# A change to a kernel

A Trainium2 kernel in Tile. Each change is traced through the code before it is run; then its result is given, and at the end why.

## The inputs

From the reference program:

~~~python
D_MODEL = 1024
BATCH = 1
SEQ = 1024
DEPTH = 1
RET_HEADS = 4
RET_DK = 256
RET_DV = 512
RET_CHUNK = 128
RET_QK_W = RET_HEADS * RET_DK
RET_V_W = RET_HEADS * RET_DV
ATT_GROUPS = ((128, 1), (512, 4), (2048, 16))
N_ATT_GROUPS = len(ATT_GROUPS)
ATT_HEADS_PER_GROUP = 4
ATT_HEAD_DIM = 128
ATT_GROUP_W = ATT_HEADS_PER_GROUP * ATT_HEAD_DIM
N_ATT_HEADS = N_ATT_GROUPS * ATT_HEADS_PER_GROUP
REL_BUCKETS = 32
REL_MAX_DIST = 2048
D_FF = 4 * D_MODEL
N_BRANCHES = 2
RMS_EPS = 1e-6
GN_EPS = 1e-5
ROPE_BASE = 10000.0
IN_SIZES = ([RET_QK_W, RET_QK_W, RET_V_W, RET_V_W]
            + [ATT_GROUP_W] * (3 * N_ATT_GROUPS)
            + [D_MODEL] * N_BRANCHES)
IN_COLS = sum(IN_SIZES)
IN_OFFSETS = [sum(IN_SIZES[:i + 1]) for i in range(len(IN_SIZES) - 1)]
kernel_name = "hybrid_retention_dilated_attn_block"
_drawn_inputs = setup_inputs
def setup_inputs(seed: int = 0) -> dict:
    key = jax.random.key(seed)
    ks = jax.random.split(key, 18)
    nrm = jax.random.normal
    f32 = jnp.float32
    return {
        "x": nrm(ks[0], (BATCH, SEQ, D_MODEL), f32),
        "c": nrm(ks[1], (BATCH, D_MODEL), f32),
        "w_ada": nrm(ks[2], (DEPTH, D_MODEL, 6 * D_MODEL), f32) * D_MODEL ** -0.5,
        "b_ada": nrm(ks[3], (DEPTH, 6 * D_MODEL), f32) * 0.02,
        "norm1_g": 1.0 + 0.02 * nrm(ks[4], (DEPTH, D_MODEL), f32),
        "w_in": nrm(ks[5], (DEPTH, D_MODEL, IN_COLS), f32) * D_MODEL ** -0.5,
        "rel_bias": nrm(ks[6], (REL_BUCKETS, N_ATT_HEADS), f32) * 0.5,
        "ret_gn_g": 1.0 + 0.02 * nrm(ks[7], (DEPTH, RET_V_W), f32),
        "ret_gn_b": 0.02 * nrm(ks[8], (DEPTH, RET_V_W), f32),
        "w_ret_out": nrm(ks[9], (DEPTH, RET_V_W, D_MODEL), f32) * RET_V_W ** -0.5,
        "w_att_out": nrm(ks[10], (DEPTH, ATT_GROUP_W, D_MODEL), f32) * ATT_GROUP_W ** -0.5,
        "w_o": nrm(ks[11], (DEPTH, D_MODEL, D_MODEL), f32) * D_MODEL ** -0.5,
        "norm2_g": 1.0 + 0.02 * nrm(ks[12], (DEPTH, D_MODEL), f32),
        "w_ff1": nrm(ks[13], (DEPTH, D_MODEL, D_FF), f32) * D_MODEL ** -0.5,
        "w_ff2": nrm(ks[14], (DEPTH, D_FF, D_MODEL), f32) * D_FF ** -0.5,
        "norm_f_g": 1.0 + 0.02 * nrm(ks[15], (D_MODEL,), f32),
    }
def setup_inputs(seed=0):
    import zlib
    import numpy as np
    out = dict(_drawn_inputs(seed))
    spreads = {}
    factors = {'norm1_g': 5.291,
     'ret_gn_g': 21.418,
     'ret_gn_b': 21.525,
     'norm2_g': 13.749,
     'norm_f_g': 21.063,
     'rel_bias': 14.762}
    for name, (base, spread) in spreads.items():
        noise = np.random.default_rng([zlib.crc32(name.encode()), seed]).standard_normal(out[name].shape)
        drawn = base * np.exp(spread * noise) if base else spread * noise
        out[name] = __import__('jax').numpy.asarray(drawn.astype(out[name].dtype))
    for name, factor in factors.items():
        out[name] = (out[name] * factor).astype(out[name].dtype)
    return out
~~~

## The kernel

This version passes the check below. Parts that the changes do not touch are left out, as marked.

~~~python
import math
from contextlib import ExitStack
import numpy as np
import concourse.bass as bass
import concourse.tile as tile
from concourse import mybir
from concourse._compat import with_exitstack
F32 = mybir.dt.float32
F32R = mybir.dt.float32r
AF = mybir.ActivationFunctionType
ALU = mybir.AluOpType
AX = mybir.AxisListType
P = 128
D = 1024
S = 1024
NK = D // P
H = 4
C = 128
NC = S // C
DV = 512
DFF = 4096
NEG = -1e30
RMS_EPS = 1e-6
GN_EPS = 1e-5
QSCALE = 128 ** -0.5
GROUPS = ((128, 1), (512, 4), (2048, 16))
GAMMA = [1.0 - 2.0 ** (-5.0 - h) for h in range(H)]
CS_ID = 0
CS_KDEC = 128
CS_QD = 132
CS_QD2 = 136
CS_ONE = 140
CS_MH = 141
CS_W = 149
VC_N1 = 0
VC_N2 = 8
VC_NF = 16
VC_BADA = 24
VC_GNG = 72
VC_GNB = 88
VC_W = 104
class Steps:
    def __init__(self, nc, pool, depth):
        self.nc, self.pool, self.depth = nc, pool, depth
        self.steps = []
        self.gate = None
    def mark(self):
        self.gate = sum(len(loads) for loads, _, _ in self.steps)
    def add(self, body, loads=(), manual=False):
        self.steps.append((list(loads), body, manual))
    def run(self, pre):
# ... lines 52 to 55 left out
        def issue(hold=None):
            state["hold"] = hold or state["hold"]
            while state["issued"] < min(state["hold"], state["used"] + self.depth):
                i = state["issued"]
                raw = self.pool.tile([P, 1024], F32, tag="raw", name=f"raw{i}")
                src = flat[i][0]
                nc.sync.dma_start(raw if len(src.shape) == 2 else raw.rearrange("p (a b) -> p a b", a=src.shape[1]), src)
                raws[i] = raw
                state["issued"] += 1
        results = [[] for _ in self.steps]
        def weights_of(s):
            return sum(getattr(p, "weight", False) for _, p in self.steps[s][0])
        def prepare(s, room, only=False):
# ... lines 69 to 71 left out
            while len(results[s]) < len(loads):
# ... lines 73 to 83 left out
                issue()
        pre(issue, lambda room: prepare(0, room), self.gate, len(flat))
        for s, (loads, body, manual) in enumerate(self.steps):
            prepare(s, len(loads))
            mine = weights_of(s)
            args = [r for r in results[s] if r is not None]
            if manual:
                body(lambda room=3 - mine: prepare(s + 1, room), *args)
            else:
                room = 3 - max(mine, 1)
# ... lines 94 to 102 left out
def block_kernel(ctx, tc, io, stop=None, dbg=None):
    nc = tc.nc
    ctx.enter_context(tc.manual_schedule())
    def fv(t):
        return t.bitcast(F32)
    dram = ctx.enter_context(tc.tile_pool(name="dram", bufs=1, space=bass.MemoryType.DRAM))
    cst = ctx.enter_context(tc.tile_pool(name="cst", bufs=1))
    wraw = ctx.enter_context(tc.tile_pool(name="wraw", bufs=3))
    whl = ctx.enter_context(tc.tile_pool(name="whl", bufs=3))
    ps_ctx = ExitStack()
    PS = {"p": ps_ctx.enter_context(tc.tile_pool(name="psum", bufs=2, space=bass.MemoryType.PSUM))}
    def ps_mm(name):
        return PS["p"].tile([P, 2, 512], F32, tag="mm", bufs=2, name=name)
    def ps_s(name, shape=(P, 512)):
        return PS["p"].tile(list(shape), F32, tag="s", bufs=PS.get("n", 4), name=name)
    def single_banks():
        ps_ctx.close()
        PS["p"] = ctx.enter_context(tc.tile_pool(name="psum1", bufs=8, space=bass.MemoryType.PSUM, reuse_waits="tile"))
        PS["n"] = 8
    vec = cst.tile([P, VC_W], F32, name="vec")
    ct = cst.tile([P, CS_W], F32, name="ct")
    mods = cst.tile([P, 48], F32, name="mods")
    a1 = cst.tile([P, NK], F32, name="a1")
    a2 = cst.tile([P, NK], F32, name="a2")
    dsh = cst.tile([P, NK // 2], F32, name="dsh")
    ident = ct[:, CS_ID:CS_ID + P]
    ones = ct[:, CS_ONE:CS_ONE + 1]
    mhalf = ct[:, CS_MH:CS_MH + 8]
    SH1, SC1, G1, SH2, SC2, G2 = (8 * i for i in range(6))
    steps = Steps(nc, wraw, 3)
    def split_w(raw):
        hi = whl.tile([P, 1024], F32R, tag="wh", name=raw.name + "h")
        lo = whl.tile([P, 1024], F32R, tag="wl", name=raw.name + "l")
        nc.scalar.copy(hi, raw)
        nc.vector.tensor_sub(lo, raw, fv(hi))
        return hi, lo
    split_w.weight = True
    def mm3(outs, w, xs, first, last, skip=False):
        wh, wl = w
        for o, (xh, xl) in zip(outs, xs):
            nc.tensor.matmul(o, wl, xh, start=first, stop=False, skip_group_check=skip)
        for o, (xh, xl) in zip(outs, xs):
            nc.tensor.matmul(o, wh, xl, start=False, stop=False, skip_group_check=skip)
        for o, (xh, xl) in zip(outs, xs):
            nc.tensor.matmul(o, wh, xh, start=False, stop=last, skip_group_check=skip)
    def wk(w, k):
        return w[0][:, k * P:(k + 1) * P], w[1][:, k * P:(k + 1) * P]
    r0 = ExitStack()
    right0 = r0.enter_context(tc.tile_pool(name="right0", bufs=1, side="right"))
    cb = right0.tile([P, 1024], F32, name="cb")
    hpool_ctx = ExitStack()
    hpool = hpool_ctx.enter_context(tc.tile_pool(name="hpool", bufs=1))
    hh = [hpool.tile([P, S], F32R, name=f"hh{k}") for k in range(NK)]
    hl = [hpool.tile([P, S], F32R, name=f"hl{k}") for k in range(NK)]
    def halves(h, l):
        return [(h[:, :512], l[:, :512]), (h[:, 512:], l[:, 512:])]
    hx = [halves(hh[k], hl[k]) for k in range(NK)]
    decay = right0.tile([P, H * C], F32, name="decay")
    cs = right0.tile([P, 2, S], F32, name="cossin")
    st_ctx = ExitStack()
    spool = st_ctx.enter_context(tc.tile_pool(name="spool", bufs=1))
    xt = [spool.tile([P, S], F32, name=f"xt{k}") for k in range(NK)]
    rb1 = spool.tile([P, S], F32, name="rb1")
    bias_d = [[dram.tile([P, 384], F32, name=f"biasd{g}_{a}") for a in range(4)] for g in range(3)]
    early = []
    def early_mod():
        i = len(early)
        if i < 16:
            t = spool.tile([P, 1024], F32, tag="em", bufs=9, name=f"em{i}")
            nc.sync.dma_start(t, io["w_ada"][(SC1, SH1)[i % 2] + i // 2])
            early.append(t)
    def rstd_rows(acc, name, pool):
        nb = acc.shape[1] // P
        ss = ps_s(name + "ss")
        for b in range(nb):
            nc.tensor.matmul(ss[:, b:b + 1], acc[:, b * P:(b + 1) * P], ones, start=True, stop=True)
        rs = pool.tile([P, 8], F32, tag="rs", bufs=2, name=name + "rs")
        nc.vector.tensor_scalar(rs[:, :nb], ss[:, :nb], 1.0 / D, RMS_EPS, op0=ALU.mult, op1=ALU.add)
        nc.gpsimd.tensor_tensor(rs[:, :nb], rs[:, :nb], mhalf[:, :nb], op=ALU.pow)
        return rs
    def rstd_bcast(rs, b0, nb, name):
        rb = ps_s(name + "rb")
        for b in range(nb):
            nc.tensor.matmul(rb[:, b * P:(b + 1) * P], rs[:, b0 + b:b0 + b + 1].to_broadcast([P, P]),
                             ident, start=True, stop=True)
        return rb[:, :nb * P]
    bs1 = spool.tile([P, NK], F32, name="bs1")
    rel = spool.tile([P, 12], F32, name="rel")
    onehot = spool.tile([P, 3 * 384], F32, name="onehot")
    rows = spool.tile([P, 12, 384], F32, name="rows")
    crow = spool.tile([P, S], F32, tag="sq", bufs=2, name="crow")[:1]
    orow = spool.tile([P, S], F32, tag="sq", bufs=2, name="orow")[:1, :P]
    acc1 = spool.tile([P, S], F32, name="acc1")
    first = {}
    def startup(issue, prepare, n_gate, n_loads):
        first["release"] = lambda: issue(n_gate)
        first["release all"] = lambda: issue(n_loads)
        nc.vector.memset(rel, 0.0)
        nc.vector.memset(rel[32:33], 1.0)
# ... lines 202 to 224 left out
        for k in range(NK):
            for j in ((slice(0, S),) if k < NK - 1 else (slice(0, 512), slice(512, S))):
                if k == 0:
                    nc.scalar.activation(acc1, xt[k], AF.Square)
                else:
                    sq = spool.tile([P, S], F32, tag="sq", bufs=2, name=f"sq{k}")
# ... lines 231 to 236 left out
            for i in products:
                bias_row(i)
        rs = [rstd_rows(acc1[:, j * 512:(j + 1) * 512], f"n1{j}", spool) for j in range(2)]
        bias_copy(9)
        prepare(1)
# ... lines 242 to 245 left out
        for j in range(2):
            nc.scalar.copy(rb1[:, j * 512:(j + 1) * 512], rstd_bcast(rs[j], 0, 4, f"n1{j}"))
        for i in (10, 11):
            bias_row(i)
        h1_scale(0)
        first["low"]()
        h1_low(0)
        mod1_sum(1)
    def bias_row(i):
        first[i] = ps_s(f"pb{i}")
        nc.tensor.matmul(first[i][:, :384], rel[:, i:i + 1].to_broadcast([P, P]),
                         onehot[:, (i // 4) * 384:(i // 4 + 1) * 384], start=True, stop=True)
    def bias_copy(i):
        nc.scalar.copy(rows[:, i, :], first.pop(i)[:, :384])
    def mod1_mul(k):
        for i in (SC1 + k, SH1 + k) if k < NK else ():
            t = early[2 * k + (i < SC1)]
            if k == 0 or i >= SC1 and k not in (3, 5, 7):
                nc.vector.scalar_tensor_tensor(t, t, 1.0, cb, op0=ALU.mult, op1=ALU.mult, accum_out=mods[:, i:i + 1])
            else:
                nc.gpsimd.tensor_mul(t, t, cb)
                first["sum", k] = first.get(("sum", k), []) + [(t, i)]
    def mod1_sum(k, n=2):
        while n > 0 and first.get(("sum", k)):
            n -= 1
            t, i = first["sum", k].pop(0)
            nc.scalar.activation(t, t, AF.Identity, accum_out=mods[:, i:i + 1])
    def mod1(k):
        mod1_mul(k)
        mod1_sum(k)
    def mod_prep(i):
        def prep(raw):
            nc.vector.scalar_tensor_tensor(raw, raw, 1.0, cb, op0=ALU.mult, op1=ALU.mult,
                                           accum_out=mods[:, i:i + 1])
            nc.vector.tensor_add(mods[:, i:i + 1], mods[:, i:i + 1], vec[:, VC_BADA + i:VC_BADA + i + 1])
        return prep
    def mod_load(i):
        return io["w_ada"][i], mod_prep(i)
    def h1_scale(k):
        sh = mods[:, SH1 + k:SH1 + k + 1]
        nc.vector.tensor_add(sh, sh, vec[:, VC_BADA + SH1 + k:VC_BADA + SH1 + k + 1])
        nc.vector.scalar_tensor_tensor(a1[:, k:k + 1], mods[:, SC1 + k:SC1 + k + 1], bs1[:, k:k + 1],
                                       vec[:, VC_N1 + k:VC_N1 + k + 1], op0=ALU.add, op1=ALU.mult)
        t = xt[k]
        nc.vector.scalar_tensor_tensor(t, t, a1[:, k:k + 1], rb1, op0=ALU.mult, op1=ALU.mult)
        nc.scalar.activation(hh[k], t, AF.Identity, bias=sh)
    def h1_low(k):
        nc.vector.scalar_tensor_tensor(hl[k], xt[k], mods[:, SH1 + k:SH1 + k + 1], fv(hh[k]),
                                       op0=ALU.add, op1=ALU.subtract)
    def proj_mm(ps, w, ks=range(NK)):
        outs = ps if isinstance(ps, list) else [ps[:, 0, :], ps[:, 1, :]]
        for k in ks:
            mm3(outs, wk(w, k), hx[k], k == 0, k == NK - 1)
    def proj_gen(ps, w):
        for k in range(NK):
            proj_mm(ps, w, [k])
            yield
    def at(gen, n, call):
        for i, _ in enumerate(gen):
            if i == n:
                call()
            yield
    def drain(gen):
        for _ in gen:
            pass
    def weave(main, n, fill, m, lag=0, rest=True):
        done = 0
        for i, _ in enumerate(main):
            while i >= lag and done * (n - lag) < (i + 1 - lag) * m:
                next(fill, None)
                done += 1
        if rest:
            drain(fill)
    ret_ctx = ExitStack()
    R = {}
    def open_ret():
        st_ctx.close()
        R["p"] = ret_ctx.enter_context(tc.tile_pool(name="ret", bufs=1, reuse_waits="tile"))
        R["state"] = R["p"].tile([P, 2, DV], F32, name="state")
        R["sh"] = R["p"].tile([P, 2, DV], F32R, name="stateh")
        R["sl"] = R["p"].tile([P, 2, DV], F32R, name="statel")
    def etile(name, dt=F32):
        return R["p"].tile([P, 1024], dt, tag="E", bufs=8, name=name)
    def vtile(name, dt=F32):
        return R["p"].tile([P, 1024], dt, tag="V", bufs=8, name=name)
    u_d = [dram.tile([P, S], F32, name=f"u{i}") for i in range(16)]
    hd = {}
    def new_head(h):
        hd.clear()
        hd["qk"] = R["p"].tile([P, 4, S], F32, tag="qk", name=f"qk{h}")
    def flat(ps):
        return ps.rearrange("p a b -> p (a b)")
    def rot1(h, i, ps, t=slice(0, S)):
        qk = hd["qk"]
        v = flat(ps) if t == slice(0, S) else ps
        nc.vector.tensor_mul(qk[:, 2 * i, t], v, cs[:, 0, t])
        nc.vector.tensor_mul(qk[:, 2 * i + 1, t], v, cs[:, 1, t])
    def rot2(h, i, ps):
        qk = hd["qk"]
        t3, t4 = vtile(f"t3_{h}{i}"), vtile(f"t4_{h}{i}")
        nc.vector.tensor_mul(t3, flat(ps), cs[:, 1, :])
        nc.vector.tensor_mul(t4, flat(ps), cs[:, 0, :])
        nc.gpsimd.tensor_sub(qk[:, 2 * i, :], qk[:, 2 * i, :], t3)
        nc.gpsimd.tensor_add(qk[:, 2 * i + 1, :], qk[:, 2 * i + 1, :], t4)
    def wv_prep(raw):
        hi, lo = etile(raw.name + "vh", F32R), etile(raw.name + "vl", F32R)
        nc.scalar.copy(hi, raw)
        nc.vector.tensor_sub(lo, raw, fv(hi))
        return hi, lo
    def jit_qk(h, c):
        p = R["p"]
        src = hd["qk"][:, :, c * C:(c + 1) * C]
        t = p.tile([P, 2, 4, C], F32R, tag="j", bufs=2, name=f"j{h}{c}")
        nc.scalar.copy(t[:, 0], src)
        nc.gpsimd.tensor_sub(t[:, 1], src, fv(t[:, 0]))
        hd["j", c] = t
    def s_kt(h, c):
# ... lines 363 to 374 left out
        sm = p.tile([P, C], F32, tag="sm", bufs=1, name=f"sm{h}{c}")
        smh = p.tile([P, C], F32R, tag="smh", bufs=2, name=f"smh{h}{c}")
        sml = p.tile([P, C], F32R, tag="sml", bufs=2, name=f"sml{h}{c}")
# ... lines 378 to 383 left out
        if pk is not None:
            kd = ct[:, CS_KDEC + h:CS_KDEC + h + 1]
            kh = p.tile([P, 2, P], F32R, tag="kh", bufs=1, name=f"kh{h}{c}")
            kl = p.tile([P, 2, P], F32R, tag="kl", bufs=1, name=f"kl{h}{c}")
# ... lines 388 to 390 left out
    def v_mm(ps, wv, c):
        tok = slice(c * C, (c + 1) * C)
        for k in range(NK):
            w = wv[k // 2]
            ws = slice((k % 2) * 512, (k % 2) * 512 + 512)
            nc.tensor.matmul(ps, hl[k][:, tok], w[0][:, ws], start=k == 0, stop=False)
            nc.tensor.matmul(ps, hh[k][:, tok], w[1][:, ws], start=False, stop=False)
            nc.tensor.matmul(ps, hh[k][:, tok], w[0][:, ws], start=False, stop=k == NK - 1)
# ... lines 399 to 416 left out
    def on_T(h, c):
        po = ps_s(f"oT{h}{c}", (P, 4, P))
        on = hd["o", c]
        for e in range(4):
            nc.tensor.transpose(po[:, e, :], on[:, e * P:(e + 1) * P], ident)
        for e in range(4):
            nc.scalar.copy(hd["on"][e][:, c * C:(c + 1) * C], po[:, e, :])
    def u_final(h):
        for e in range(4):
            i = h * 4 + e
            t = hd["on"][e]
            nc.scalar.activation(t, t, AF.Identity, scale=vec[:, VC_GNG + i:VC_GNG + i + 1],
                                 bias=vec[:, VC_GNB + i:VC_GNB + i + 1])
            (nc.gpsimd if e % 2 == 0 else nc.vector).tensor_mul(t, t, hd["srg"][e])
            nc.sync.dma_start(u_d[i], t)
    def chunk(h, c, ahead, w=None):
# ... lines 433 to 473 left out
        bn = p.tile([P, 6], F32, tag="bn", bufs=2, name=f"bn{h}{c}")
        ba = p.tile([P, 2], F32, tag="ba", bufs=2, name=f"ba{h}{c}")
        gr = p.tile([P, 1], F32, tag="gr", bufs=2, name=f"gr{h}{c}")
# ... lines 477 to 481 left out
        on = p.tile([P, DV], F32, tag="on", bufs=1, name=f"onm{h}{c}")
# ... lines 483 to 486 left out
    def head_tail(h):
        on_T(h, NC - 1)
        u_final(h)
    def wsplit(ap):
        return ap, split_w
# ... lines 492 to 534 left out
    def early_split(raw):
        hi = whl.tile([P, 1024], F32R, tag="wh", name=raw.name + "h")
        lo = whl.tile([P, 1024], F32R, tag="wl", name=raw.name + "l")
        nc.scalar.copy(hi, raw)
        first["w"] = hi, lo
        first["low"] = lambda: nc.vector.tensor_sub(lo, raw, fv(hi))
        return hi, lo
    early_split.weight = True
    def step_third(w):
        open_ret()
        new_head(0)
        rot1(0, 0, first["ps"][0])
        rot2(0, 0, first["ps"][1])
        for j, ps in enumerate(first["ps"][2]):
            rot1(0, 1, ps, slice(512 * j, 512 * j + 512))
# ... lines 550 to 552 left out
        def body(w):
            ps = ps_mm(f"qkp{h}{which}{i}")
            if which == 0 and i == 0:
                proj_mm(ps, w, range(0, 4))
                on_T(h - 1, NC - 1)
                proj_mm(ps, w, range(4, 8))
                u_final(h - 1)
                new_head(h)
            else:
                proj_mm(ps, w)
            (rot1, rot2)[i](h, which, ps)
# ... lines 564 to 566 left out
    def run_v(h):
        def body(*ws):
            v_proj(h, ws)
        return body
    va_d = [dram.tile([S, 512], F32, name=f"vad{g}") for g in range(3)]
    def att_v(g):
        def body(*ws):
            for c in range(NC):
                ps = ps_s(f"av{g}{c}")
                v_mm(ps, ws, c)
                if c % 2 == 0:
                    t = vtile(f"av{g}{c}")
                o = t[:, DV * (c % 2):DV * (c % 2) + DV]
                nc.scalar.copy(o, ps)
                nc.sync.dma_start(va_d[g][c * C:(c + 1) * C], o)
        return body
# ... lines 583 to 596 left out
    A = {}
    att_ctx = ExitStack()
    right_ctx = ExitStack()
    def open_att():
        ret_ctx.close()
        r0.close()
        A["r1"] = right_ctx.enter_context(tc.tile_pool(name="right1", bufs=1, side="right", reuse_waits="tile"))
        A["p"] = att_ctx.enter_context(tc.tile_pool(name="att", bufs=1, reuse_waits="tile"))
    def ring(name, dt=F32R):
        return A["p"].tile([P, 1024], dt, tag="ring", bufs=8, name=name)
    GW = (1920, 1536, 1024)
    def pslice(g, t, blk):
        if g == 0:
            return (t[:, 0:128], 1) if blk == 0 else (t[:, 128 + 256 * (blk - 1):128 + 256 * blk], 2)
        if g == 1:
            r, n = blk // 2, blk % 2
            return (t[:, 384 * r:384 * r + 128], 1) if n == 0 else (t[:, 384 * r + 128:384 * r + 384], 2)
        return t[:, 128 * blk:128 * (blk + 1)], 1
    def tok(g, blk):
        return slice(128 * blk, 128 * blk + 128)
    def keys(g, blk):
        if g == 0 and blk > 0 or g == 1 and blk % 2 == 1:
            return slice(128 * (blk - 1), 128 * (blk + 1))
        return tok(g, blk)
    def by_blocks(ps, g):
        v = flat(ps)
        if g == 1:
            return v.rearrange("p (n i r) -> p r n i", n=2, r=4)
        if g == 2:
            return v.rearrange("p (i r) -> p r i", r=8)
        return v
    def shaped(t, g):
        if g == 1:
            return t.rearrange("p (r n i) -> p r n i", r=4, n=2)
        if g == 2:
            return t.rearrange("p (r i) -> p r i", r=8)
        return t
    SB = {
# ... lines 635 to 638 left out
    def bias_load(pair):
        bt = A["p"].tile([P, 1280], F32, tag="bias", name=f"bias{pair}")
# ... lines 641 to 652 left out
    def bias_of(g, a, full):
        bt = A["bias"]
        if g < 2:
            b = bt[:, 512 * g + 256 * a:512 * g + 256 * a + 256]
            return b if full else b[:, 128:256]
        return bt[:, 1024 + 128 * a:1024 + 128 * a + 128]
    def att_q(pair, g, a, w, ps, is_q):
        t = "q" if is_q else "k"
        hi, lo = ring(f"{t}h{pair}{g}{a}"), ring(f"{t}l{pair}{g}{a}")
        src, h_, l_ = by_blocks(ps, g), shaped(hi, g), shaped(lo, g)
        if is_q:
            nc.scalar.mul(h_, src, QSCALE)
            nc.vector.scalar_tensor_tensor(l_, src, QSCALE, fv(h_), op0=ALU.mult, op1=ALU.subtract)
        else:
            nc.scalar.copy(h_, src)
            nc.vector.tensor_sub(l_, src, fv(h_))
        A[t, g, a] = (hi, lo)
    def scores_gen(pair, g, a):
        p = A["p"]
        (qh, ql), (kh, kl) = A["q", g, a], A["k", g, a]
        t = p.tile([P, GW[g]], F32, tag=f"P{g}", bufs=2, name=f"P{pair}{g}{a}")
# ... lines 674 to 701 left out
    def scores_end(pair, g, a):
# ... lines 703 to 713 left out
        ng = p.tile([P, 8], F32, tag="ng", bufs=2, name=f"ng{pair}{g}{a}")
# ... lines 715 to 718 left out
    def v_rows(pair, g, j):
        t = va_d[g]
        if g == 0:
            o, ap = 512 * j, [[512, P], [128 * 512, 4], [1, 256]]
        elif g == 1:
            o, ap = 512 * j, [[4 * 512, P], [512, 4], [1, 256]]
        else:
            o, ap = 4 * j, [[8 * 512, P], [512, 4], [1, 256]]
        return bass.AP(tensor=t.tensor, offset=t.offset + 512 * o + 256 * pair, ap=ap)
    def v_prep(pair, g, j):
        def prep(raw):
            if g == 0:
                hi, lo = (A["r1"].tile([P, S], F32R, tag="att", bufs=8, name=f"{n}{pair}{g}{j}") for n in ("vh", "vl"))
            else:
                hi, lo = ring(f"vh{pair}{g}{j}"), ring(f"vl{pair}{g}{j}")
            nc.scalar.copy(hi, raw)
            nc.vector.tensor_sub(lo, raw, fv(hi))
            A["v", g, j] = (hi, lo)
        return prep
    def vblk(g, blk, a, i):
        j, b = (blk % 2, blk // 2) if g == 1 else (blk // 4, blk % 4)
        t = A["v", g, j][i]
        o = b * 256 + a * 128
        return t[:, o:o + 128]
    def natural(t, g, x):
        if g == 0:
            ap = [[x, P], [P * x, 8], [1, x]]
        elif g == 1:
            ap = [[4 * x, P], [x, 4], [512 * x, 2], [1, x]]
        else:
            ap = [[8 * x, P], [x, 8], [1, x]]
        return bass.AP(tensor=t.tensor, offset=t.offset, ap=ap)
    def blocks(t, g):
        return t.rearrange("p (r n) x -> p r n x", n=2) if g == 1 else t
    def stats_out(pair, g):
        if g == 1:
            A["stn"] = A["p"].tile([P, 3, 8, 4], F32, tag="stn", name=f"stn{pair}")
        d = dram.tile([S, 4], F32, name=f"std{pair}{g}")
        nc.sync.dma_start(natural(d, g, 4), blocks(A["st"][:, g], g))
        nc.sync.dma_start(A["stn"][:, g], natural(d, 0, 4))
    def weights(pair):
        p, st = A["p"], A["st"]
        stn = [st[:, 0], A["stn"][:, 1], A["stn"][:, 2]]
        mx = p.tile([P, 8, 2], F32, tag="mx", name=f"mx{pair}")
        wt = p.tile([P, 3, 8, 2], F32, tag="wt", name=f"wt{pair}")
        pr = p.tile([P, 3, 8, 2], F32, tag="pr", name=f"pr{pair}")
        sm = p.tile([P, 8, 2], F32, tag="ssum", name=f"ssum{pair}")
        wg = p.tile([P, 2, 8, 2], F32, tag="wg", name=f"wg{pair}")
# ... lines 767 to 779 left out
        for g in (1, 2):
            d = dram.tile([S, 2], F32, name=f"wtd{pair}{g}")
# ... lines 782 to 784 left out
    def pscale(g, a):
        t, w = A["P", g, a], A["w", g]
        for blk in range(8):
            v = pslice(g, t, blk)[0]
            if a == 0:
                nc.vector.tensor_scalar_mul(v, v, w[:, blk, a:a + 1])
            else:
                nc.scalar.mul(v, v, w[:, blk, a:a + 1])
        A["scaled", g, a] = True
    PT = {
# ... lines 795 to 799 left out
    def pv_tr(pair, g, a, bank):
        p, t = A["p"], A["P", g, a]
        pt = ps_s(f"pt{pair}{g}{a}{bank[0]}")
        for i, (q, half, k) in enumerate(bank):
            nc.tensor.transpose(pt[:, i * 128:(i + 1) * 128], pslice(g, t, q)[0][:, half * 128:half * 128 + 128], ident)
        n = len(bank) * 128
        ph = p.tile([P, 512], F32R, tag="pth", bufs=3, name=f"pth{pair}{g}{a}{bank[0]}")
        pl = p.tile([P, 512], F32R, tag="ptl", bufs=3, name=f"ptl{pair}{g}{a}{bank[0]}")
        nc.scalar.copy(ph[:, :n], pt[:, :n])
        nc.vector.tensor_sub(pl[:, :n], pt[:, :n], fv(ph[:, :n]))
        return ph, pl
    def pv_mm(g, a, bank, pt, acc, seen):
        ph, pl = pt
        runs = []
# ... lines 814 to 828 left out
    def pv_end(pair, g, a, acc):
# ... lines 830 to 837 left out
        if g == 2:
            h = 2 * pair + a
            ah = A["r1"].tile([P, S], F32R, tag="att", bufs=8, name=f"ah{h}")
            al = A["r1"].tile([P, S], F32R, tag="att", bufs=8, name=f"al{h}")
# ... lines 842 to 848 left out
        def mm(g, a, bank, pt):
            if (g, a) not in accs:
                accs[g, a] = (ps_mm(f"pv{pair}{g}{a}"), set())
            pv_mm(g, a, bank, pt, *accs[g, a])
            if bank is PT[g][-1]:
                pv_end(pair, g, a, accs[g, a][0])
                return True
            return False
# ... lines 857 to 867 left out
    def weave_pv(main, n, pair, *groups):
        parts, waits = sum(4 * len(PT[g]) for g in groups), 2 * len(groups) + 1
        heavy = max(1.0, (parts - waits) / max(1, n - waits))
        total = parts + waits * (heavy - 1)
        done = share = 0
        for wait in pv(pair, *groups):
            share += heavy if wait else 1
            while done * total < share * n:
                next(main, None)
                done += 1
        drain(main)
    combos = [(g, a) for g in range(3) for a in range(2)]
    def att_step(pair, i, is_q):
        g, a = combos[i]
        def body(*args):
# ... lines 883 to 900 left out
            if i == 0 and is_q:
                A["st"] = A["p"].tile([P, 3, 8, 4], F32, tag="st", name=f"st{pair}")
# ... lines 903 to 909 left out
    gate_d = [dram.tile([P, S], F32, name=f"gated{i}") for i in range(8)]
    def cover_step(pair, n):
        i = 4 * pair + n
        def body(w):
# ... lines 914 to 930 left out
            if n == 3:
                t = A["r1"].tile([P, S], F32, tag="att", bufs=8, name=f"g0{i}s")
# ... lines 933 to 937 left out
    def v_loads(pair, g):
        return [(v_rows(pair, g, j), v_prep(pair, g, j)) for j in range(2)]
# ... lines 940 to 947 left out
    G = {}
    gate_ctx = ExitStack()
    mh_ctx = ExitStack()
    def gate_step(b, i):
        def body(*args):
            w = args[-1]
            ps = ps_mm(f"gate{b}{i}")
            if i == 0:
                weave_pv(at(proj_gen(ps, w), 5, args[0]), NK - 1, 1, 1, 2)
                att_ctx.close()
                G["p"] = gate_ctx.enter_context(
                    tc.tile_pool(name="gates", bufs=1, side="right", reuse_waits="tile"))
            else:
                proj_mm(ps, w)
            t = G["p"].tile([P, S], F32, tag=f"g{b}", bufs=8, name=f"g{b}{i}")
            nc.scalar.activation(t, flat(ps), AF.Sigmoid)
            G[b, i] = t
            for j in {0: (), 7: (6, 7)}.get(i, (i - 1,)):
                G[0, j] = G["p"].tile([P, S], F32, tag="g0", bufs=8, name=f"g0{j}")
# ... lines 967 to 973 left out
    def open_mh():
        hpool_ctx.close()
        G["mh"] = mh_ctx.enter_context(tc.tile_pool(name="mh", bufs=1, reuse_waits="tile"))
        nc.vector.scalar_tensor_tensor(a2, mods[:, SC2:SC2 + NK], 1.0, vec[:, VC_N2:VC_N2 + NK],
                                       op0=ALU.add, op1=ALU.mult)
        G["mp"] = mh_ctx.enter_context(tc.tile_pool(name="mp", bufs=1, reuse_waits="tile"))
        sh = mods[:, SH2:SH2 + NK].rearrange("p (m j) -> p m j", j=2)
        nc.vector.tensor_sub(dsh, sh[:, :, 0], sh[:, :, 1])
    def mh(name):
        return G["mh"].tile([P, 512], F32R, tag="mh", bufs=32, name=name)
    def u_prep(h, e):
        def prep(raw):
# ... lines 986 to 993 left out
            else:
                hi = A["r1"].tile([P, S], F32R, tag="att", bufs=8, name=f"uh{h}{e}")
                lo = A["r1"].tile([P, S], F32R, tag="att", bufs=8, name=f"ul{h}{e}")
# ... lines 997 to 1001 left out
    def k4_mm(ps, w, f, xs):
        for k in range(4):
            mm3(ps if isinstance(ps, list) else [ps[:, 0, :], ps[:, 1, :]], wk(w, 4 * f + k), xs[k], k == 0, k == 3)
    def att_out_step(j):
        def body(w):
            xs = [halves(*A["att", h]) for h in range(4)]
            for f in range(2):
                ps = ps_mm(f"ao{j}{f}")
                k4_mm(ps, w, f, xs)
                m = G[1, 2 * j + f]
                nc.vector.tensor_mul(m, m, flat(ps))
        return body
    def ret_out_step(h, j):
        def body(w):
            xs = [G["u", h, e] for e in range(4)]
            for f in range(2):
# ... lines 1018 to 1021 left out
                t = G["mp"].tile([P, S], F32, tag="rl", bufs=2, name=f"rt{h}{i}")
                nc.vector.tensor_mul(t, flat(ps), sg)
                (nc.vector if h == H - 1 else nc.gpsimd).tensor_add(m, m, t)
                if h == H - 1:
                    r = []
                    for hf in range(2):
                        s = m[:, 512 * hf:512 * hf + 512]
                        hi, lo = mh(f"mh{i}{hf}"), mh(f"ml{i}{hf}")
                        nc.scalar.copy(hi, s)
                        nc.vector.tensor_sub(lo, s, fv(hi))
# ... lines 1032 to 1045 left out
    def x1_load(f, src=None):
        t = G["p"].tile([P, S], F32, tag="g0", bufs=8, name=f"x1{'r' if src else ''}_{f}")
        nc.sync.dma_start(t, (src or io["xT"])[f])
        G["x1", f] = t
    def norm_acc(x, f, key, pool):
        n = x.shape[1]
        if f == 0:
            acc = pool.tile([P, 512], F32, tag="nacc", bufs=2, name=f"acc{key}")[:, :n]
            nc.scalar.activation(acc, x, AF.Square)
            G["acc", key] = acc
        else:
            sq = pool.tile([P, 512], F32, tag="nsq", bufs=2, name=f"sq{key}{f}")[:, :n]
            nc.scalar.activation(sq, x, AF.Square)
            (nc.vector if f == 7 else nc.gpsimd).tensor_add(G["acc", key], G["acc", key], sq)
    def wo_step(hf, f):
        def body(w):
            if hf == 0 and f == 0:
                x1_load(6)
                x1_load(7)
            if hf == 0 and f < 4:
                w1_load(f % 2, 1 + f // 2)
            if (hf, f) in EARLY:
                wprep(*EARLY[hf, f])
            if hf == 1 and f in (5, 6):
                w1_load(2, f - 4)
            hs = slice(512 * hf, 512 * hf + 512)
            ps = ps_s(f"wo{hf}{f}")
            for k in range(NK):
                mm3([ps], wk(w, k), [G["m", k][hf]], k == 0, k == NK - 1)
            if hf == 1 and f == 2:
                G["rs"] = rstd_rows(G["acc", "n20"], "n20", G["mp"])
            if hf == 1 and f == 3:
                G["rb"] = rstd_bcast(G["rs"], 0, 4, "n20")
            x = G["x1", f][:, hs]
            nc.vector.scalar_tensor_tensor(x, ps, mods[:, G1 + f:G1 + f + 1], x, op0=ALU.mult, op1=ALU.add)
            nc.sync.dma_start(x1_d[f][:, hs], x)
            norm_acc(x, f, f"n2{hf}", G["mp"])
            if hf == 1 and f >= 3:
                h2_first(((0, 1), (2, 3), (4, 5), (6,), (7,))[f - 3])
        return body
    x1_d = [dram.tile([P, S], F32, name=f"x1d{f}") for f in range(8)]
    X = {}
    EARLY = {(0, 4): ((0, "11"), (1, "11")), (0, 5): ((0, "12"), (1, "12")), (0, 6): ((0, "s1"), (0, "s3")),
             (0, 7): ((1, "s1"), (1, "s3")), (1, 0): ((0, "22"), (1, "22")), (1, 6): ((0, "s2"), (0, "s4")),
             (1, 7): ((1, "s2"), (1, "s4"))}
    def h2_first(ks):
        def low():
            k, t, lo, hi = G.pop("h2low")
            nc.vector.scalar_tensor_tensor(lo, t, mods[:, SH2 + k:SH2 + k + 1], fv(hi), op0=ALU.add, op1=ALU.subtract)
        for k in ks:
            t = G["x1", k][:, :512]
            nc.vector.scalar_tensor_tensor(t, t, a2[:, k:k + 1], G["rb"], op0=ALU.mult, op1=ALU.mult)
            hi, lo = mh(f"h2h{k}"), mh(f"h2l{k}")
            nc.scalar.activation(hi, t, AF.Identity, bias=mods[:, SH2 + k:SH2 + k + 1])
            X[("11", "21")[k % 2], k // 2] = (hi, lo)
            if "h2low" in G:
                low()
            G["h2low"] = (k, t, lo, hi)
        if ks[-1] == NK - 1:
            low()
    for hf in range(2):
        for f in range(8):
            steps.add(wo_step(hf, f), [wsplit(io["w_o"][f])])
    steps.mark()
    M, W1 = {}, {}
    NQ = DFF // 256
    ORDER = ("11", "s1", "s3", "s2", "12", "22", "s4")
    OPERAND = {"11": "11", "12": "21", "s1": "t1", "s2": "t2", "s3": "t3", "22": "t4", "s4": "22"}
    BANK = {"11": 0, "12": 0, "s1": 1, "s4": 1, "s2": 2, "s3": 3, "22": 3}
    a_d = [dram.tile([P, S], F32, name=f"ad{t}") for t in range(2 * NQ)]
    wslots = ["g1"] * 4 + ["att*"] * 4 + ["att"] * 2 + ["wh", "att", "wl", "att"] + ["wh", "wl"] * 2
    def w1_load(q, part):
        if q < 2:
            t = G["p"].tile([P, 1024], F32, tag="g1", bufs=8, name=f"w1r{q}{part}")
        elif q < 3:
            t = wraw.tile([P, 1024], F32, tag="raw", name=f"w1r{q}{part}")
        else:
            t = G["p"].tile([P, 1024], F32, tag="g0", bufs=8, name=f"w1r{q}{part}")
        nc.sync.dma_start(t, io["w_ff1"][2 * q + part - 1])
        W1[q, part] = t
    def wprep(*items):
        for q, n in items:
            b11, b12 = W1[q, 1][:, :512], W1[q, 1][:, 512:]
            b21, b22 = W1[q, 2][:, :512], W1[q, 2][:, 512:]
            if n in ("s1", "s2", "s3", "s4"):
                if n == "s1":
                    W1[q, "sum"] = G["mp"].tile([P, 2, 512], F32, tag="rl", bufs=2, name=f"ws{q}")
                src = W1[q, "sum"][:, int(n == "s3")]
                x, y = {"s1": (b21, b22), "s2": (src, b11), "s3": (b21, b11), "s4": (src, b12)}[n]
                nc.vector.tensor_add(src, x, y)
            else:
                src = {"11": b11, "12": b12, "22": b22}[n]
            tag = wslots.pop(0)
            if tag[:3] == "att":
                t = A["r1"].tile([P, 1024], F32R, tag="att", bufs=8, name=f"wc{q}{n}")
            elif tag == "g1":
                t = G["p"].tile([P, 1024], F32R, tag="g1", bufs=8, name=f"wc{q}{n}")
            else:
                t = whl.tile([P, 1024], F32R, tag=tag, name=f"wc{q}{n}")
            nc.scalar.copy(t[:, :512], src)
            nc.vector.tensor_sub(t[:, 512:], src, fv(t[:, :512]))
            W1[q, n] = t, tag
    def product(q, n, ms=range(4)):
        bank = BANK[n]
        M.setdefault(("ps", q), [None] * 4)
        if M["ps", q][bank] is None:
            M["ps", q][bank] = ps_s(f"f1{q}{bank}")
        t, tag = W1[q, n]
        o = M["ps", q][bank]
        for m in ms:
            mm3([o], (t[:, m * P:m * P + P], t[:, 512 + m * P:512 + m * P + P]), [X[OPERAND[n], m]],
                m == 0 and n not in ("12", "s4", "22"), m == 3, True)
        if ms[-1] == 3 and tag in ("att", "wh", "wl"):
            wslots.append(tag)
    def relu2(q, n, src):
        if ("out", q) not in M:
            M["out", q] = [G["p"].tile([P, S], F32, tag="g0", bufs=8, name=f"a{2 * q + i}") for i in range(2)]
# ... lines 1163 to 1172 left out
    def post(q, n):
        a, d, b, c = M["ps", q]
        if n == "11":
            M["u", q] = G["mp"].tile([P, 512], F32, tag="nsq", bufs=2, name=f"u{q}")
            nc.scalar.copy(M["u", q], a)
        elif n == "s2":
            M["v", q] = G["mp"].tile([P, 512], F32, tag="h2t", bufs=2, name=f"v{q}")
            nc.vector.tensor_sub(M["u", q], M["u", q], b)
            nc.vector.tensor_sub(M["v", q], c, M["u", q])
            relu2(q, "22", (M["v", q], d))
        elif n == "12":
            relu2(q, "11", (a,))
        elif n == "22":
            relu2(q, "21", (c, M["u", q]))
        elif n == "s4":
            relu2(q, "12", (M["u", q], d))
    def x_split(name, m, src, pool, tag, bufs, k=None):
        if tag == "mh":
            hi, lo = mh(f"x{name}{m}h"), mh(f"x{name}{m}l")
        else:
            t = pool.tile([P, 1024], F32R, tag=tag, bufs=bufs, name=f"x{name}{m}")
            hi, lo = t[:, :512], t[:, 512:]
        X[name, m] = hi, lo
        if k is None:
            nc.scalar.copy(hi, src)
            return lambda: nc.vector.tensor_sub(lo, src, fv(hi))
        sh = mods[:, SH2 + k:SH2 + k + 1]
        nc.scalar.activation(hi, src, AF.Identity, bias=sh)
        return lambda: nc.vector.scalar_tensor_tensor(lo, src, sh, fv(hi), op0=ALU.add, op1=ALU.subtract)
    def ff1(ahead):
        def t_(k, half):
            return G["x1", k][:, 512 * half:512 * half + 512]
        def norm(k):
            t = t_(k, 1)
            nc.vector.scalar_tensor_tensor(t, t, a2[:, k:k + 1], G["rb"], op0=ALU.mult, op1=ALU.mult)
        single_banks()
        product(0, "11")
        G["rs"] = rstd_rows(G["acc", "n21"], "n21", G["mp"])
        post(0, "11")
        product(1, "11")
        post(1, "11")
        product(0, "12", range(0, 1))
        G["rb"] = rstd_bcast(G["rs"], 0, 4, "n21")
        product(0, "12", range(1, 4))
        product(1, "12")
        low = None
        for m in range(4):
            norm(2 * m)
            t1 = t_(2 * m, 0)
            nc.vector.tensor_sub(t1, t1, t_(2 * m, 1))
            if low:
                low()
            low = x_split("t1", m, t1, None, "mh", 32)
        norm(1)
        low()
        product(0, "s1")
        product(1, "s1")
        lows = []
        for m in range(4):
            if m > 0:
                norm(2 * m + 1)
            lows.append(x_split("22", m, t_(2 * m + 1, 1), None, "mh", 32, 2 * m + 1))
            t3 = t_(2 * m, 1)
            nc.vector.scalar_tensor_tensor(t3, t3, dsh[:, m:m + 1], t_(2 * m + 1, 1), op0=ALU.add, op1=ALU.subtract)
            if m > 0:
                low()
            low = x_split("t3", m, t3, G["p"], "g1", 8)
        low()
        product(0, "s3")
        product(1, "s3")
        for l in lows:
            l()
        for m in range(4):
            k = 2 * m + 1
            t2 = t_(k, 1)
            nc.vector.scalar_tensor_tensor(t2, t2, mods[:, SH2 + k:SH2 + k + 1], t_(2 * m, 0), op0=ALU.add, op1=ALU.add)
            if m > 0:
                low()
            low = x_split("t2", m, t2, G["p"], "g1", 8)
        low()
        product(0, "s2")
        product(1, "s2")
        for m in range(4):
            k = 2 * m + 1
            t4 = t_(k, 0)
            nc.vector.scalar_tensor_tensor(t4, t4, mods[:, SH2 + k:SH2 + k + 1], t_(k, 1), op0=ALU.add, op1=ALU.subtract)
            if m > 0:
                low()
            low = x_split("t4", m, t4, A["r1"], "att", 8)
        low()
        for k in range(NK):
            del G["x1", k]
# ... lines 1265 to 1267 left out
        for q in range(2):
            post(q, "s2")
        for q in range(2):
            post(q, "12")
        sums = [(q, n) for q in range(2, NQ) for n in ORDER]
        items = [(q, n) for n in ("s4", "22") for q in range(2)] + sums
        for i, (q, n) in enumerate(items):
            if q == NQ - 2 and n == "s4":
# ... lines 1276 to 1279 left out
            if q == NQ - 1:
                if n in ("s2", "12"):
                    for f in range(3):
                        x1_load(f + 3 * (n == "12"), x1_d)
            product(q, n)
            while sums and len(wslots) > 1:
                wprep(sums.pop(0))
            post(q, n)
            if q == NQ - 1 and n == "12":
                ahead()
        x1_load(6, x1_d)
        x1_load(7, x1_d)
    def a_prep(t):
        def prep(raw):
            pool, tag = ((G["p"], "g1"), (A["r1"], "att"))[t // 4 % 2]
            hi = pool.tile([P, S], F32R, tag=tag, bufs=8, name=f"a{t}h")
            lo = pool.tile([P, S], F32R, tag=tag, bufs=8, name=f"a{t}l")
            nc.scalar.copy(hi, raw)
            nc.vector.tensor_sub(lo, raw, fv(hi))
            M["a", t] = (hi, lo)
        return prep
    def ff2(c, j):
        def body(w):
            xs = [halves(*M["a", 4 * c + k]) for k in range(4)]
            for f in range(2):
                i = 2 * j + f
                ps = [ps_s(f"f2{c}{i}{hf}") for hf in range(2)]
                k4_mm(ps, w, f, xs)
                for hf in range(2):
                    x = G["x1", i][:, 512 * hf:512 * hf + 512]
                    nc.vector.scalar_tensor_tensor(x, ps[hf], mods[:, G2 + i:G2 + i + 1], x, op0=ALU.mult, op1=ALU.add)
        return body
    RUNS = ((0, 512), (512, 256), (768, 256))
    WL = {}
    def last_prep(j):
        def prep(raw):
            for f in range(2):
                src = raw[:, 512 * f:512 * f + 512]
                hi, lo = mh(f"wlh{j}{f}"), mh(f"wll{j}{f}")
                nc.scalar.copy(hi, src)
                nc.vector.tensor_sub(lo, src, fv(hi))
                WL[2 * j + f] = (hi, lo)
        return prep
    def ff2_last(r, j):
        t0, n = RUNS[r]
        hs = slice(t0, t0 + n)
        def body():
            for i in (2 * j, 2 * j + 1):
# ... lines 1328 to 1331 left out
                x = G["x1", i][:, hs]
                nc.vector.scalar_tensor_tensor(x, ps, mods[:, G2 + i:G2 + i + 1], x, op0=ALU.mult, op1=ALU.add)
                norm_acc(x, i, f"nf{r}", G["mp"])
            if r > 0 and j == 0:
                fin_rows(r - 1)
# ... lines 1337 to 1351 left out
    def fin_rows(r):
        G["rs", r] = rstd_rows(G["acc", f"nf{r}"], f"nf{r}", G["mp"])
    def fin_bcast(r):
        G["rb", r] = rstd_bcast(G["rs", r], 0, RUNS[r][1] // P, f"nf{r}")
    def fin_out(r, tiles):
        t0, n = RUNS[r]
        hs = slice(t0, t0 + n)
        for i in tiles:
            if i % 2 == 0:
                G["fo", r] = staging(r, i)
            o = G["fo", r]
            nc.vector.scalar_tensor_tensor(o[:, i % 2, :], G["x1", i][:, hs], vec[:, VC_NF + i:VC_NF + i + 1],
                                           G["rb", r], op0=ALU.mult, op1=ALU.mult)
            if i % 2 == 1:
                nc.sync.dma_start(io["out"][i - 1:i + 1].rearrange("f p t -> p f t")[:, :, hs], o)
    def staging(r, i):
        n = RUNS[r][1]
        if n == 512:
            t = G["mp"].tile([P, 1024], F32, tag="rl", bufs=2, name=f"out{r}{i}")
        else:
            t = G["mh"].tile([P, 512], F32, tag="mh", bufs=32, name=f"out{r}{i}")
        return t.rearrange("p (f t) -> p f t", f=2)
    nff = DFF // P
    steps.add(ff1, manual=True)
# ... lines 1376 to 1388 left out
def _cols(w):
    k, n = w.shape
    return np.ascontiguousarray(w.reshape(k // P, P, n // P, P).transpose(2, 1, 0, 3)).reshape(n // P, P, -1)
def _pairs(w):
    k, n = w.shape
    t = w.reshape(k // 256, 2, P, n // 256, 2, P).transpose(3, 4, 2, 1, 0, 5)
    return np.ascontiguousarray(t).reshape(n // P, P, -1)
def _k4(w):
    k = w.shape[0]
    t = w.reshape(k // 512, 4, P, 4, 2, P).transpose(0, 3, 2, 4, 1, 5)
    return np.ascontiguousarray(t).reshape(k // 512 * 4, P, 1024)
def _vcols(w, width):
    n = w.shape[1] // width
    kk = 1024 // width
    t = w.reshape(NK // kk, kk, P, n, width).transpose(3, 0, 2, 1, 4)
    return np.ascontiguousarray(t).reshape(n * (NK // kk), P, 1024)
def _vec(v):
    return np.asarray(v).reshape(-1, P).T
# ... lines 1407 to 1425 left out
    def bucket(d):
        large = 16 + (np.log(np.maximum(d, 1).astype(f) / f(16)) / f(math.log(2048 / 16)) * f(16)).astype(np.int32)
        return np.where(d < 16, d, np.minimum(large, 31))
# ... lines 1429 to 1439 left out
def pack(x, c, w_ada, b_ada, norm1_g, w_in, rel_bias, ret_gn_g, ret_gn_b,
         w_ret_out, w_att_out, w_o, norm2_g, w_ff1, w_ff2, norm_f_g):
    A = np.asarray
    w = A(w_in)[0]
    att = w[:, 6144:10752].reshape(1024, 3, 3, 512)
# ... lines 1445 to 1468 left out
def kernel(**inputs):
# ... lines 1470 to 1474 left out
    for name, a in packed.items():
        arrays[f"in_{name}_dram"] = a
        io[name] = nc.dram_tensor(f"in_{name}_dram", a.shape, mybir.dt.from_np(a.dtype), kind="ExternalInput").ap()
    io["out"] = nc.dram_tensor("out_0_dram", (NK, P, S), F32, kind="ExternalOutput").ap()
# ... lines 1479 to 1484 left out
~~~

## The check

Each version is built for the chip and then run in the instruction-level simulator with its race detector on. The run must end, and the outputs must be finite and agree with the reference within bounds. A version can fail by a data race, a semaphore race, a deadlock, NaN or inf, wrong values, a read of memory that it has not written, or a refusal by the build. The simulator fills memory that was never written with NaN and refuses most reads of bytes that still belong to an earlier tile. Tile gives a tile its slot at its first write; tiles of one tag take their slots in the order in which the code first writes them, while other ready work may be reordered; a deadlock over slots is found when the kernel is built.

## Change 1, to the kernel above

~~~diff
--- before.py
+++ after.py
@@ -171,11 +171,13 @@
             t = spool.tile([P, 1024], F32, tag="em", bufs=9, name=f"em{i}")
             nc.sync.dma_start(t, io["w_ada"][(SC1, SH1)[i % 2] + i // 2])
             early.append(t)
-    def rstd_rows(acc, name, pool):
+    def rstd_rows(acc, name, pool, meanwhile=None):
         nb = acc.shape[1] // P
         ss = ps_s(name + "ss")
         for b in range(nb):
             nc.tensor.matmul(ss[:, b:b + 1], acc[:, b * P:(b + 1) * P], ones, start=True, stop=True)
+        if meanwhile:
+            meanwhile()
         rs = pool.tile([P, 8], F32, tag="rs", bufs=2, name=name + "rs")
         nc.vector.tensor_scalar(rs[:, :nb], ss[:, :nb], 1.0 / D, RMS_EPS, op0=ALU.mult, op1=ALU.add)
         nc.gpsimd.tensor_tensor(rs[:, :nb], rs[:, :nb], mhalf[:, :nb], op=ALU.pow)
@@ -1076,12 +1078,12 @@
                 G["rs"] = rstd_rows(G["acc", "n20"], "n20", G["mp"])
             if hf == 1 and f == 3:
                 G["rb"] = rstd_bcast(G["rs"], 0, 4, "n20")
+            if hf == 1 and f >= 4:
+                h2_first(((0, 1), (2, 3), (4, 5), (6, 7))[f - 4])
             x = G["x1", f][:, hs]
             nc.vector.scalar_tensor_tensor(x, ps, mods[:, G1 + f:G1 + f + 1], x, op0=ALU.mult, op1=ALU.add)
             nc.sync.dma_start(x1_d[f][:, hs], x)
             norm_acc(x, f, f"n2{hf}", G["mp"])
-            if hf == 1 and f >= 3:
-                h2_first(((0, 1), (2, 3), (4, 5), (6,), (7,))[f - 3])
         return body
     x1_d = [dram.tile([P, S], F32, name=f"x1d{f}") for f in range(8)]
     X = {}
@@ -1206,14 +1208,16 @@
             t = t_(k, 1)
             nc.vector.scalar_tensor_tensor(t, t, a2[:, k:k + 1], G["rb"], op0=ALU.mult, op1=ALU.mult)
         single_banks()
-        product(0, "11")
-        G["rs"] = rstd_rows(G["acc", "n21"], "n21", G["mp"])
+        product(0, "11", range(3))
+        G["rs"] = rstd_rows(G["acc", "n21"], "n21", G["mp"], lambda: wprep((2, "11"), (2, "s1")))
+        product(0, "11", range(3, 4))
         post(0, "11")
-        product(1, "11")
+        product(1, "11", range(2))
+        G["rb"] = rstd_bcast(G["rs"], 0, 4, "n21")
+        product(1, "11", range(2, 4))
         post(1, "11")
-        product(0, "12", range(0, 1))
-        G["rb"] = rstd_bcast(G["rs"], 0, 4, "n21")
-        product(0, "12", range(1, 4))
+        wprep((2, "s3"))
+        product(0, "12")
         product(1, "12")
         low = None
         for m in range(4):
@@ -1237,40 +1241,46 @@
             if m > 0:
                 low()
             low = x_split("t3", m, t3, G["p"], "g1", 8)
-        low()
+        def t2(m):
+            k = 2 * m + 1
+            t = t_(k, 1)
+            lows[m]()
+            nc.vector.scalar_tensor_tensor(t, t, mods[:, SH2 + k:SH2 + k + 1], t_(2 * m, 0), op0=ALU.add, op1=ALU.add)
+            return x_split("t2", m, t, G["p"], "g1", 8)
         product(0, "s3")
         product(1, "s3")
-        for l in lows:
-            l()
         for m in range(4):
-            k = 2 * m + 1
-            t2 = t_(k, 1)
-            nc.vector.scalar_tensor_tensor(t2, t2, mods[:, SH2 + k:SH2 + k + 1], t_(2 * m, 0), op0=ALU.add, op1=ALU.add)
-            if m > 0:
-                low()
-            low = x_split("t2", m, t2, G["p"], "g1", 8)
+            l = t2(m)
+            low()
+            low = l
         low()
         product(0, "s2")
         product(1, "s2")
-        for m in range(4):
+        def t4(m):
             k = 2 * m + 1
-            t4 = t_(k, 0)
-            nc.vector.scalar_tensor_tensor(t4, t4, mods[:, SH2 + k:SH2 + k + 1], t_(k, 1), op0=ALU.add, op1=ALU.subtract)
-            if m > 0:
-                low()
-            low = x_split("t4", m, t4, A["r1"], "att", 8)
+            t = t_(k, 0)
+            nc.vector.scalar_tensor_tensor(t, t, mods[:, SH2 + k:SH2 + k + 1], t_(k, 1), op0=ALU.add, op1=ALU.subtract)
+            return x_split("t4", m, t, A["r1"], "att", 8)
+        low = t4(0)
+        post(0, "s2")
         low()
+        low = t4(1)
+        post(1, "s2")
+        low()
+        low = t4(2)
+        l = t4(3)
+        low()
+        l()
         for k in range(NK):
             del G["x1", k]
         for q in (3, 4):
             for part in (1, 2):
                 w1_load(q, part)
         for q in range(2):
-            post(q, "s2")
-        for q in range(2):
             post(q, "12")
         sums = [(q, n) for q in range(2, NQ) for n in ORDER]
         items = [(q, n) for n in ("s4", "22") for q in range(2)] + sums
+        sums = sums[3:]
         for i, (q, n) in enumerate(items):
             if q == NQ - 2 and n == "s4":
                 first["release all"]()
~~~

### Trace

1. Hunks in diff order.
 - `rstd_rows` gains `meanwhile`, called between the `ss` matmuls and the `rs` tile (PSUM tag "s", SBUF tag "rs").
 - `wo_step`: `h2_first` moves ahead of the x1 update, starts at f=4, and its k lists become (0,1),(2,3),(4,5),(6,7) (tag "mh", PSUM `G["rb"]`).
 - `ff1` opening: "11" of q=0 is cut at m=3 and "11" of q=1 at m=2. `wprep` of (2,"11"), (2,"s1") and (2,"s3") is called early (tags wh, wl, rl). `rb` moves into q=1's "11".
 - `ff1` middle: the `low()` after the t3 loop goes; `t2(m)` takes over `lows[m]()`; the t2 loop is rewritten.
 - `ff1` end: `t4(m)` is interleaved with `post(q,"s2")` (tags att, g0, h2t); `sums = sums[3:]`.

2. `h2_first` in `wo_step`. It reads `G["x1", k][:, :512]`, updated in pass hf=0, while the update now following it touches columns 512 to 1023. At f=4, k is 0,1; at f=7, k is 6,7, whose first halves were finished at (0,6) and (0,7). `G["rb"]` is set at f=3, before first use at f=4. Low parts: k=7 pops k=6's entry, then `ks[-1] == NK - 1` pops k=7's. All eight lows are written, before `ff1`.

3. Could `rb` starve "s" (4 slots) in the wo steps? `rb` is held while wo14 to wo17 are written, and its last reader follows wo17's matmuls in code both before and after the change. Three slots remain for wo14 to wo17, each freed by its own vector update and none waiting on `rb`'s release. That closes.

4. Are the tiles that `wprep((2,"11"), (2,"s1"))` reads loaded? `if hf == 1 and f in (5, 6): w1_load(2, f - 4)` loads parts 1 and 2 of q=2. Yes.

5. `wslots` counted: 4 g1, 4 att*, 2 att, then wh, att, wl, att, then wh, wl, wh, wl, 18 in all. The EARLY items pop 14, leaving wh, wl, wh, wl at `ff1`. The three early preps pop wh, wl, wh; one wl remains. (0,"s2") holds one wh slot, so the two new wh tiles make three of 3; they take slots that the earlier w_o weights give up. For wl, (1,"s2") and one new tile leave room.
 The "rl" tile ws2 takes a slot of ws0 or ws1, last read by the "s4" preps at (1,6) and (1,7). Closed.

6. Does `sums = sums[3:]` agree? `items` is built from the full list first. The slice drops (2,"11"), (2,"s1"), (2,"s3"), exactly those already prepared. The next prep is (2,"s2"), and it reads `W1[2,"sum"][:, 0]`, written by "s1". Consistent.

7. Split products. `product(0,"11",range(3))` starts f100's bank with m=0; `ss` then takes another bank, since two live tiles have separate banks. The Trainium skill's PSUM page says a `first_mm` matmul clears bits only in its own bank over the quadrants written, so the `ss` and `rb` starts leave the open groups of f100 and f110 alone. The resumed m=3, and m=2,3 for q=1, accumulate. First-write order in tag "s" is still f100, ss, f110, rb, then the rest: ten tiles on eight slots, with f102 and f112 needing `ss` and `rb` released. Their last readers, `tensor_scalar` and `norm(7)`, both come earlier in code. Closed.

8. The t3 loop. It runs m=0..3 with
 `if m > 0: low()` and `low = x_split("t3", m, t3, G["p"], "g1", 8)`.
 `x_split` with k None issues `nc.scalar.copy(hi, src)` at once and returns a closure that does `nc.vector.tensor_sub(lo, src, fv(hi))`.
 Trip m=0: hi of tile 0 written; no call, because the guard is m>0. Trip m=1: `low()` writes lo of tile 0. Trip m=2: lo of tile 1. Trip m=3: lo of tile 2, then hi of tile 3, and `low` now holds tile 3's closure.

9. Is that last closure called before its reader? The old text had `low()` right after the loop, and the diff removes it. What follows is `def t2(m)`, which only defines, then `product(0, "s3")` and `product(1, "s3")`. The next call of `low` is in the new loop: `l = t2(m)`, `low()`, `low = l`. On m=0 this is where tile 3's lo is written, after both products in code.

10. Does "s3" read that half? `OPERAND["s3"]` is "t3", so at m=3 `mm3` gets `X["t3", 3]` = (hi, lo) with `lo = t[:, 512:]`. Its second loop issues `nc.tensor.matmul(o, wh, xl, ...)` with xl that lo. So `product(0,"s3")` reads 512 columns of tile xt33 that no instruction has yet written in code order.
 Could Tile still order the write first? Dependencies come from access history as instructions are traced: the later subtract is a write after a read, so it waits for the matmul. The order is fixed the wrong way, and reordering of ready work cannot undo it.

11. What do those bytes hold? The tile has its slot from its first write, the scalar copy into `t[:, :512]`. Tag "g1" has 8 slots, and earlier occupants were full 1024-column tiles (the gate results, the w1 raws and the wc tiles). The upper half of the slot therefore still belongs to one of those; no write of xt33 has covered it. The simulator refuses such a read.

12. Rest of the middle. `t2(m)` calls `lows[m]()` before overwriting t_(k,1), so the "22" lows are written from the right source, and "22" is only read in "s4". t2's lows: trips 1..3 call the previous trip's `l`, and the final `low()` closes m=3 before `product(0,"s2")`. Only t3's m=3 is late, and its source t_(6,1) is still intact when it runs.

13. End of `ff1`. `post(0,"s2")` after `t4(0)` reaches `relu2(q, "22", ...)`, which makes two "g0" tiles while the odd x1 tiles live. Even x1 tiles are done after the t2 loop and its lows, so four slots are free when `post(q,"s2")` makes its tiles. relu2's inner lines are left out. `t4(2)`, `t4(3)`, `low()`, `l()` write all lows before "22" of q=0 uses t4. `post(q,"s2")` finds banks 1, 2 and 3 complete. Nothing fails here on the printed lines.

14. Weighing. The one fault is the moved `low()` of t3: certain on every schedule, met at `product(0,"s3")`, m=3. Wrong values or NaN could only follow if that read were let through. Forecast: the simulator stops at the matmul that reads xt33's lower-part columns, which are unwritten and still another tile's data.

Verdict before the run: it reads memory that it has not written, or goes out of bounds (chance of passing: 3 in 100).

### Result

The version read memory that it had not written, or went out of bounds.

~~~text
RuntimeError: Attempt to read data for sbuf tensor xt33_12317 (id: 1377) accessed memory that's potentially conflicting with
  - w1r11_11525 (line 1121, id: 1265)
~~~

## Trying a fix

Steps 9 to 11 found this fault: xt33_12317 (id 1377) is the tile read too early, and w1r11_11525 (line 1121, id 1265) is the earlier "g1" occupant. The last t3 `low()` must precede both "s3" products and need not be repeated on trip m=0.

~~~diff
--- before.py
+++ after.py
@@ -1242,4 +1242,5 @@
                 low()
             low = x_split("t3", m, t3, G["p"], "g1", 8)
+        low()
         def t2(m):
             k = 2 * m + 1
@@ -1252,5 +1253,6 @@
         for m in range(4):
             l = t2(m)
-            low()
+            if m > 0:
+                low()
             low = l
         low()
~~~

Both halves of xt33 are now written before `product(0, "s3")` reads them. The guard leaves one call per t3 and t2 closure, and the final `low()` still closes t2's m=3. No tile or slot is added. The remaining risk is what the stop hid: the results of the t4 part, and the left-out lines of `relu2`. The printed counts close, so a pass is likely. Chance of passing: 88 in 100.

The patched version passed the check.

The pass confirms that tile 3's t3 low half is now written before "s3" reads it; the patched version was not run on a chip. The patch cures the fault. It gives up one part of the change, the start of `t2(0)` ahead of that last t3 `low()`. The early preps, the split products and the interleaved `t4` stay, but no run tested any of them alone.

## Why change 1 failed

The deciding rule, stated by the check, is that most reads may not touch bytes that still belong to an earlier tile. In the original kernel the `low()` straight after the t3 loop kept it.

A chip would be harmed (not run): by the code the matmul is ordered before the subtract, so "s3" would use the slot's leftover values and give wrong sums.

The trace in hindsight. Steps 8 to 11 decided it and hold. Step 11 listed "the w1 raws" among the tag's earlier occupants, and the message named one of them.

The counts of steps 5 and 7 hold when recounted: 18 entries in `wslots`, 14 popped, ten "s" tiles on eight slots.

Step 13 left `relu2`'s inner lines open. The patched version passed with the moved `h2_first`, the early `wprep` calls and the interleaved `t4`, which settles those doubts for the check only. The trace named no second fault, and none showed.

To carry over. When a loop defers each trip's second write by one trip through a returned closure and the change moves or removes the call after the loop, find where the last trip's closure now runs and compare that with the first reader of that half.
